# A change to a kernel

A Trainium2 kernel in Tile. Each change is traced through the code before it is run; then its result is given, and at the end why.

## The inputs

From the reference program:

~~~python
D_MODEL = 1024
BATCH = 1
SEQ = 256
DEPTH = 2
GRID_W = 64
CTX_LEN = 256
EPS = 1e-6
N_MOD = 9
D_FF = 2816
CONV_A_W = 256
CONV_A_K = 3
SGU_W = 256
SGU_GROUPS = 4
SGU_GROUP_W = SGU_W // SGU_GROUPS
CHUNK = 128
DA_HEADS = 4
DA_HEAD_DIM = 64
DA_W = DA_HEADS * 2 * DA_HEAD_DIM
ROPE_BASE = 10000.0
ROPE_NF = DA_HEAD_DIM // 4
Q_BLOCK = 128
CONF_W = 256
CONF_K = 31
N_BRANCH = 4
A_OFF = 0
B_OFF = A_OFF + 3 * CONV_A_W
Q_OFF = B_OFF + 2 * SGU_W
K_OFF = Q_OFF + DA_W
V_OFF = K_OFF + DA_W
D_OFF = V_OFF + DA_W
G_OFF = D_OFF + 2 * CONF_W
IN_COLS = G_OFF + N_BRANCH * D_MODEL
kernel_name = "hybrid_gated_mixers_dit_block"
_drawn_inputs = setup_inputs
def setup_inputs(seed: int = 0) -> dict:
    key = jax.random.key(seed)
    ks = iter(jax.random.split(key, 32))
    def nrm(shape, scale):
        return scale * jax.random.normal(next(ks), shape, jnp.float32)
    L, D = DEPTH, D_MODEL
    return {
        "x": nrm((BATCH, SEQ, D), 1.0),
        "c": nrm((BATCH, D), 1.0),
        "ctx": nrm((BATCH, CTX_LEN, D), 1.0),
        "c_ctx": nrm((D,), 1.0),
        "w_ada": nrm((L, D, N_MOD * D), 0.5 * D ** -0.5),
        "b_ada": nrm((L, N_MOD * D), 0.02),
        "norm_g": 1.0 + nrm((L, 3, D), 0.02),
        "ffn1_w1": nrm((L, D, D_FF), D ** -0.5),
        "ffn1_w3": nrm((L, D, D_FF), D ** -0.5),
        "ffn1_w2": nrm((L, D_FF, D), D_FF ** -0.5),
        "ffn2_w1": nrm((L, D, D_FF), D ** -0.5),
        "ffn2_w3": nrm((L, D, D_FF), D ** -0.5),
        "ffn2_w2": nrm((L, D_FF, D), D_FF ** -0.5),
        "w_in": nrm((L, D, IN_COLS), D ** -0.5),
        "conv_a_w": nrm((L, CONV_A_K, CONV_A_W), CONV_A_K ** -0.5),
        "w_a_out": nrm((L, CONV_A_W, D), CONV_A_W ** -0.5),
        "sgu_w": nrm((L, SGU_GROUPS, CHUNK, CHUNK), CHUNK ** -0.5),
        "sgu_b": nrm((L, SGU_GROUPS, CHUNK), 0.02),
        "w_b_out": nrm((L, SGU_W, D), SGU_W ** -0.5),
        "lam_p": nrm((L, 4, DA_HEAD_DIM), 0.1),
        "subln_g": 1.0 + nrm((L, 2 * DA_HEAD_DIM), 0.02),
        "w_c_out": nrm((L, DA_W, D), DA_W ** -0.5),
        "conf_dw": nrm((L, CONF_K, CONF_W), CONF_K ** -0.5),
        "conf_db": nrm((L, CONF_W), 0.02),
        "conf_ln_g": 1.0 + nrm((L, CONF_W), 0.02),
        "conf_ln_b": nrm((L, CONF_W), 0.02),
        "w_d_out": nrm((L, CONF_W, D), CONF_W ** -0.5),
        "w_o": nrm((L, D, D), D ** -0.5),
        "final_g": 1.0 + nrm((D,), 0.02),
    }
def setup_inputs(seed=0):
    import zlib
    import numpy as np
    out = dict(_drawn_inputs(seed))
    spreads = {}
    factors = {'norm_g': 4.042,
     'sgu_b': 41.232,
     'lam_p': 8.0,
     'subln_g': 64.0,
     'conf_db': 55.934,
     'conf_ln_g': 64.0,
     'conf_ln_b': 64.0,
     'final_g': 7.633}
    for name, (base, spread) in spreads.items():
        noise = np.random.default_rng([zlib.crc32(name.encode()), seed]).standard_normal(out[name].shape)
        drawn = base * np.exp(spread * noise) if base else spread * noise
        out[name] = jnp.asarray(drawn.astype(out[name].dtype))
    for name, factor in factors.items():
        out[name] = (out[name] * factor).astype(out[name].dtype)
    return out
~~~

## The kernel

This version passes the check below. Parts that the changes do not touch are left out, as marked.

~~~python
import itertools
from contextlib import ExitStack
import numpy as np
import concourse.bass as bass
import concourse.tile as tile
from concourse import mybir
from concourse._compat import with_exitstack
from concourse.masks import make_identity
F32 = mybir.dt.float32
F32R = mybir.dt.float32r
BF16 = mybir.dt.bfloat16
I32 = mybir.dt.int32
AF = mybir.ActivationFunctionType
ALU = mybir.AluOpType
PSUM = bass.MemoryType.PSUM
P = 128
D = 1024
KD = D // P
SEQ = 256
T = 2 * SEQ
DEPTH = 2
D_FF = 2816
KF = D_FF // P
CW = 256
CONF_K = 31
PAD = CONF_K // 2
HEADS = 4
EPS = 1e-6
NRAW, NW, NA = 6, 3, 36
NMM, NT2 = 3, 5
AHEAD, KEEP_LATE, ADA_LATE = 33, 200, 100
BACK, FRONT = 4, 3
JOIN = 2
HK = 3
DLAG = 2
LAG = 2
WARM = 20
LOADS = 3
ADA_FROM = 3
CONV = {1: 10, 2: 12}
SUBS = ((0, 8), (8, 16), (16, 22))
GC = float(np.sqrt(2.0 / np.pi))
LAM_INIT = [0.8 - 0.6 * float(np.exp(-0.3 * l)) for l in range(DEPTH)]
X_ = slice(0, SEQ)
C_ = slice(SEQ, T)
ALL = slice(0, T)
def f32(ap):
    return ap.bitcast(F32)
@with_exitstack
def backbone(ctx: ExitStack, tc: tile.TileContext, a: dict, out: bass.AP):
    nc = tc.nc
    pin = [False]
    class Engine:
        def __init__(self, e):
            self.e = e
        def __getattr__(self, name):
            f = getattr(self.e, name)
            if not pin[0]:
                return f
            def g(*x, **y):
                return tc.keep_in_program_order(f(*x, **y))
            return g
    V, S, G, PE, SP = (Engine(e) for e in (nc.vector, nc.scalar, nc.gpsimd, nc.tensor, nc.sync))
    cst = ctx.enter_context(tc.tile_pool(name="cst", bufs=1))
    act = ctx.enter_context(tc.tile_pool(name="act", bufs=1))
    wts = ctx.enter_context(tc.tile_pool(name="wts", bufs=1))
    tmp = ctx.enter_context(tc.tile_pool(name="tmp", bufs=1))
    sml = ctx.enter_context(tc.tile_pool(name="sml", bufs=1))
    psm = ctx.enter_context(tc.tile_pool(name="psm", bufs=NMM, space=PSUM))
    psx = ctx.enter_context(tc.tile_pool(name="psx", bufs=7 - NMM, space=PSUM))
    pst = ctx.enter_context(tc.tile_pool(name="pst", bufs=1, space=PSUM))
    n_ = [0]
    def nm(s):
        n_[0] += 1
        return f"{s}_{n_[0]}"
    def T2(dt=F32, tag="t2", bufs=NT2):
        return tmp.tile([P, T] if dt is not BF16 else [P, 2, T], dt, tag=tag, bufs=bufs, name=nm(tag))
    def A2(dt=F32R):
        return act.tile([P, T], dt, tag="a2", bufs=NA, name=nm("a2"))
    def HL(n):
        if 2 * n > T:
            return A2(), A2()
        t = A2()
        return t[:, :n], t[:, n:2 * n]
    def small(shape, dt=F32, tag="s", bufs=4):
        return sml.tile(shape, dt, tag=tag, bufs=bufs, name=nm(tag))
    def pmm():
        return psm.tile([P, T], F32, tag="mm", name=nm("mm"))
    def pax():
        return psx.tile([P, T], F32, tag="ax", name=nm("ax"))
    def pstat():
        return pst.tile([P, T], F32, tag="st", name=nm("st"))
    mhalf = cst.tile([P, 4], F32, name="mhalf")
    G.memset(mhalf, -0.5)
    s32 = cst.tile([P, KD, 32], F32, name="s32")
    G.memset(s32, 0.0)
    ident = cst.tile([P, P], F32, name="ident")
    make_identity(nc, ident)
    ones = cst.tile([P, 1], F32, name="ones")
    G.memset(ones, 1.0)
    cs = cst.tile([P, KD, 2], F32, name="cs")
    SP.dma_start(cs, a["cs"])
    XS = [act.tile([P, KD, SEQ], F32, tag=f"X{s}", bufs=1, name=f"X{s}") for s in range(2)]
    for s in range(2):
        for k in range(0, KD, KD // 2):
            SP.dma_start(XS[s][:, k:k + KD // 2, :], a["xT"][s][:, k:k + KD // 2, :])
    def X(m, c):
        return XS[c.start // SEQ][:, m, :]
    late = []
    def cload(name, shape, now=False):
        t = cst.tile(shape, F32, name=f"c_{name}")
        if now:
            G.dma_start(t, a[name])
        else:
            late.append((t, a[name]))
        return t
    b_ada = cload("b_ada", [P, DEPTH, 72, 2], True)
    norm_g = cload("norm_g", [P, DEPTH, 3, KD, 2], True)
    final_g = cload("final_g", [P, KD])
    rope = cload("rope", [P, 2, SEQ])
    conv_a = cload("conv_a", [P, DEPTH, 2, 3])
    conf_dw = cload("conf_dw", [P, DEPTH, 2, CONF_K])
    conf_v = cload("conf_v", [P, DEPTH, 3, 2])
    subln = cload("subln", [P, DEPTH])
    th = small([P, KD, 2], tag="sc")
    S.activation(th, cs, AF.Tanh, scale=0.5)
    V.tensor_scalar(th, th, 0.5, 0.5, ALU.mult, ALU.add)
    V.tensor_tensor(s32[:, :, 0:2], th, cs, ALU.mult)
    s_b = cst.tile([P, 2, D], F32, name="s_b")
    def late_loads():
        SP.dma_start(s_b, a["cs_b"])
        for t, src in late + list(zip(sgu_b, (a["sgu_b"][l] for l in range(DEPTH)))):
            SP.dma_start(t, src)
    def silu_b():
        for s in range(2):
            for o in range(0, D, T):
                th = T2()
                S.activation(th, s_b[:, s, o:o + T], AF.Tanh, scale=0.5)
                V.tensor_scalar(th, th, 0.5, 0.5, ALU.mult, ALU.add)
                V.tensor_tensor(s_b[:, s, o:o + T], th, s_b[:, s, o:o + T], ALU.mult)
    sgu_b = [cst.tile([P, 2, P], F32, name=f"sgub{l}") for l in range(DEPTH)]
    nlam = cst.tile([P, DEPTH], F32, name="nlam")
    sg = cst.tile([P, DEPTH], F32, name="sg")
    def constants():
        pin[0] = True
        lam_p = T2().rearrange("p (l i d) -> p l i d", l=DEPTH, i=4)
        G.dma_start(lam_p, a["lam_p"])
        lt = T2()[:, :DEPTH * 128].rearrange("p (l i d) -> p l i d", l=DEPTH, i=2)
        V.tensor_tensor(lt, lam_p[:, :, 0::2, :], lam_p[:, :, 1::2, :], ALU.mult)
        ls = small([P, DEPTH, 2], tag="ls", bufs=1)
        V.tensor_reduce(ls, lt, mybir.AxisListType.X, ALU.add)
        S.activation(ls, ls, AF.Exp)
        V.tensor_tensor(nlam, ls[:, :, 1], ls[:, :, 0], ALU.subtract)
        for l in range(DEPTH):
            V.tensor_scalar(nlam[:, l:l + 1], nlam[:, l:l + 1], -LAM_INIT[l], None, ALU.add)
            V.tensor_scalar(sg[:, l:l + 1], subln[:, l:l + 1], 1 - LAM_INIT[l], None, ALU.mult)
        pin[0] = False
    mods = [cst.tile([P, 72, 2], F32, name=f"mod{l}") for l in range(DEPTH)]
    nrm_a = [[cst.tile([P, KD, 2], F32, name=f"na{l}{i}") for i in range(3)] for l in range(DEPTH)]
    nrm_b = lambda l, i: mods[l][:, 3 * i * KD:(3 * i + 1) * KD, :]
    gate = [[cst.tile([P, KD, 2], F32, name=f"gt{l}{i}") for i in range(3)] for l in range(DEPTH)]
    def raw_load(src, n, ahead=AHEAD):
        r = wts.tile([P, 1024], F32, tag="raw", bufs=NRAW, name=nm("raw"))
        with tc.high_priority(offset=ahead):
            SP.dma_start(r[:, :n], src)
        return r
    class Weights(list):
        wide = 1024
    def split_to(hi, lo, r, o, n, prio=AHEAD, eng=None):
        with tc.high_priority(offset=prio):
            S.copy(hi[:, :n], r[:, o:o + n])
            step = T if eng is None else SEQ
            for q in range(0, n, step):
                e = min(n, q + step)
                (eng or V).tensor_tensor(lo[:, q:e], r[:, o + q:o + e], f32(hi[:, q:e]), ALU.subtract)
        return hi, lo
    def split(r, o, n, eng=None, prio=AHEAD):
        hi = wts.tile([P, 1024], F32R, tag="whi", bufs=NW, name=nm("whi"))
        lo = wts.tile([P, 1024], F32R, tag="wlo", bufs=NW, name=nm("wlo"))
        return Weights([split_to(hi, lo, r, o, n, prio, eng)])
    kept = {}
    def half_tiles(r, prio):
        w = Weights(split_to(A2(), A2(), r, x, T, prio) for x in range(0, 1024, T))
        w.wide = T
        return w
    def keep(key, src, n=2048):
        for o in range(0, n, 1024):
            r = raw_load(src[:, o:o + 1024], 1024)
            kept.setdefault(key, []).append(half_tiles(r, -KEEP_LATE))
    def pair(key, src, pinned=False):
        if key in kept:
            return kept[key]
        rs = [raw_load(src[:, o:o + 1024], 1024) for o in (0, 1024)]
        pin[0] = pinned
        ws = [split(r, 0, 1024) for r in rs]
        pin[0] = False
        return ws
    def mm3(ps, lhs, rhs, start, stop):
        (lh, ll), (rh, rl) = lhs, rhs
        PE.matmul(ps, lh, rh, start=start, stop=False)
        PE.matmul(ps, lh, rl, start=False, stop=False)
        PE.matmul(ps, ll, rh, start=False, stop=stop)
    def wk(w, k, n=P):
        i, o = divmod(k * n, w.wide)
        return tuple(x[:, o:o + n] for x in w[i])
    def cols(t, c):
        return t[0][:, c], t[1][:, c]
    def mods_ready(l, j, k):
        i, what = divmod(j, 3)
        v = mods[l][:, j * KD + k.start:j * KD + k.stop, :]
        if what == 1:
            V.scalar_tensor_tensor(nrm_a[l][i][:, k, :], v, 1.0, norm_g[:, l, i, k, :], ALU.add, ALU.mult)
        elif what == 2:
            V.tensor_scalar(gate[l][i][:, k, :], v, 1.0 if i == 1 else 0.25, None, ALU.mult)
    def ada_steps(l, js):
        for j in js:
            for k in range(KD):
                m = j * KD + k
                r = raw_load(a["w_ada"][l, m // 2][:, m % 2 * D:(m % 2 + 1) * D], D)
                with tc.high_priority(offset=-ADA_LATE):
                    for s in range(2):
                        junk = T2(BF16)
                        V.tensor_tensor_reduce(out=junk.rearrange("p a b -> p (a b)"),
                                               in0=r, in1=s_b[:, s, :], scale=1.0,
                                               scalar=0.0, op0=ALU.mult, op1=ALU.add,
                                               accum_out=mods[l][:, m, s:s + 1])
                yield
            v = mods[l][:, j * KD:(j + 1) * KD, :]
            V.tensor_tensor(v, v, b_ada[:, l, j * KD:(j + 1) * KD, :], ALU.add)
            mods_ready(l, j, slice(0, KD))
    def first_load(k):
        r = [A2(F32) for _ in range(4)]
        for x in range(4):
            SP.dma_start(r[x], a["w_ada0"][k][:, x * T:(x + 1) * T])
        return r, raw_load(a["ffn_a0"][k], 768, 0)
    def ada_first(k, r):
        ps = pax()
# ... lines 238 to 252 left out
        mods_ready(0, 1, slice(k, k + 1))
    def rsqrt(v, n):
        y = small([P, n], tag=f"ry{n}")
        G.tensor_tensor(y, v, mhalf[:, :n], ALU.pow)
        return y
    def bcast(ps, col):
        PE.matmul(ps, col.to_broadcast([P, P]), ident, start=True, stop=True)
    sq_acc = {}
    def square_in(m, c):
        key = c.start
        if key not in sq_acc:
            sq_acc[key] = tmp.tile([P, SEQ], F32, tag="ssq", bufs=2, name=nm("ssq"))
            S.activation(sq_acc[key], X(m, c), AF.Square)
            return
        sq = T2()
# ... lines 268 to 272 left out
    rms_out = []
    def rms(c, acc=None):
        if acc is None:
            acc = sq_acc.pop(c.start)
        nt = (c.stop - c.start) // P
        ps = pstat()
        for t in range(nt):
            PE.matmul(ps[:, t:t + 1], acc[:, t * P:(t + 1) * P], ones, start=True, stop=True)
        v = small([P, nt], tag="ms")
        V.tensor_scalar(v, ps[:, :nt], 1.0 / D, EPS, ALU.mult, ALU.add)
        y = rsqrt(v, nt)
        yield
        pb = pax()
        for t in range(nt):
            bcast(pb[:, t * P:(t + 1) * P], y[:, t:t + 1])
        rms_out.append(pb[:, :nt * P])
    def modulate(l, i, c, h, rb, k):
        s = c.start // SEQ
        t = T2()
        V.scalar_tensor_tensor(t[:, c], X(k, c), nrm_a[l][i][:, k, s:s + 1], rb, ALU.mult, ALU.mult)
        yield
        b = nrm_b(l, i)[:, k, s:s + 1]
        S.activation(h[k][0][:, c], t[:, c], AF.Identity, bias=b)
        V.scalar_tensor_tensor(h[k][1][:, c], t[:, c], b, f32(h[k][0][:, c]), ALU.add, ALU.subtract)
    def modulated(l, i, c, h):
        yield from rms(c)
        rb = rms_out.pop()
        for k in range(KD):
            for _ in modulate(l, i, c, h, rb, k):
                pass
            if k % HK == HK - 1:
                yield
    def h_tiles():
        return [tuple(act.tile([P, T], F32R, tag=f"h{x}", bufs=KD, name=nm("h" + x)) for x in "hl")
                for k in range(KD)]
    def residual(m, ps, l, i, c):
        for s in range(c.start // SEQ, c.stop // SEQ):
            xs = slice(s * SEQ, (s + 1) * SEQ)
            V.scalar_tensor_tensor(X(m, xs), ps[:, s * SEQ - c.start:(s + 1) * SEQ - c.start],
                                   gate[l][i][:, m, s:s + 1], X(m, xs), ALU.mult, ALU.add)
    def together(ws, h, cc):
        m = cc.stop - cc.start
        qs = [pmm() for _ in ws]
        for k in range(len(h)):
            for q, w in zip(qs, ws):
                mm3(q[:, :m], wk(w, k), cols(h[k], cc), k == 0, k == len(h) - 1)
        return qs
    def halves(c):
        return [slice(o, o + SEQ) for o in range(c.start, c.stop, SEQ)]
    pend = []
    def later(g):
        pend.append(g)
        return g
    def tick():
        for g in list(pend):
            try:
                next(g)
            except StopIteration:
                pend.remove(g)
    def settle(g):
        while g in pend:
            try:
                next(g)
            except StopIteration:
                pend.remove(g)
    def order(ms, c, front=0, back=0):
        if c.stop - c.start == SEQ:
            return [(m, c, True) for m in ms]
        x, y = halves(c)
        f, b = ms[:front], ms[len(ms) - back:]
        def apart(one):
            return [(m, x, True) for m in one] + [(m, y, m != one[-1]) for m in one[::-1]]
        return apart(f) + [(m, c, True) for m in ms[front:len(ms) - back]] + apart(b)
    class Norms:
        def __init__(self, l, i):
            self.l, self.i, self.h, self.g = l, i, None, {}
            self.left = {0: KD, SEQ: KD}
        def add(self, m, c):
            for hh in halves(c):
                square_in(m, hh)
                self.left[hh.start] -= 1
                if not self.left[hh.start]:
                    self.g[hh.start] = later(self.make(hh))
        def make(self, hh):
            self.h = self.h or h_tiles()
            return modulated(self.l, self.i, hh, self.h)
        def need(self, c):
            for hh in halves(c):
                if hh.start in self.g:
                    settle(self.g[hh.start])
            return self.h
    class Final(Norms):
        def __init__(self):
            self.h, self.g, self.left = None, {}, {0: KD}
            self.xg = [A2(F32).rearrange("p (k t) -> p k t", k=2) for _ in range(KD // 2)]
        def make(self, c):
            yield from rms(c)
            rb = rms_out.pop()
            for o in range(0, KD, 2):
                t = T2().rearrange("p (k t) -> p k t", k=2)
                V.tensor_tensor(t, self.xg[o // 2], rb.unsqueeze(1).to_broadcast([P, 2, SEQ]), ALU.mult)
                (SP if o % 4 else S).dma_start(out[:, o:o + 2, :], t)
        def add(self, m, c):
            super().add(m, c)
            S.mul(self.xg[m // 2][:, m % 2, :], X(m, c), final_g[:, m:m + 1])
    def swiglu(ps, g, cc):
        m = cc.stop - cc.start
        t = T2()
        S.activation(t[:, :m], ps[0][:, :m], AF.Tanh, scale=0.5)
        u = T2()
        V.scalar_tensor_tensor(u[:, :m], t[:, :m], 1.0, ps[0][:, :m], ALU.add, ALU.mult)
        V.tensor_tensor(u[:, :m], u[:, :m], ps[1][:, :m], ALU.mult)
        S.copy(g[0][:, cc], u[:, :m])
        V.tensor_tensor(g[1][:, cc], u[:, :m], f32(g[0][:, cc]), ALU.subtract)
    def ffn(l, f, src, c, nxt, ada=(), first=None, ahead=()):
        i = 2 * f
        pre = {}
        ada = iter(ada)
        for lo_j, hi_j in SUBS:
            g = {}
            js = list(range(lo_j, hi_j))
            if lo_j == 0 and first is not None:
                g = first()
                js = js[len(g):]
            g.update({j: HL(c.stop - c.start) for j in js})
            for j, cc, fresh in order(js, c, front=FRONT if lo_j == 0 and first is None else 0):
                h = src.need(cc)
                if c == X_ and lo_j == j == 0:
                    pre[2] = pair(None, a["ffn_a"][l, f, 2], True)
                if fresh:
                    w = pre.pop(j) if j in pre else pair(("ffn", j), a["ffn_a"][l, f, j])
                m = cc.stop - cc.start
                if lo_j == 0 and j < 2:
                    ps = together(w, h, cc)
                else:
                    ps = []
                    for y in range(2):
                        ps += together(w[y:y + 1], h, cc)
                        if first is not None or j >= ADA_FROM or lo_j:
                            next(ada, None)
                swiglu(ps, g[j], cc)
                if kept and cc.stop == c.stop and j == (0 if c == ALL else 1):
                    kept.clear()
                tick()
                if hi_j == KF and j >= hi_j - len(ahead):
                    ahead[j - hi_j]()
            nk = hi_j - lo_j
            last = hi_j == KF
            ws = {}
            qs = {}
            for n, (m, cc, fresh) in enumerate(order(list(range(KD)), c, back=BACK if last else 0)):
                for x in (range(JOIN) if n == 0 else (m,) if n >= JOIN and fresh else ()):
                    r = raw_load(a["ffn_b"][l, f, x][:, lo_j * P:hi_j * P], nk * P)
                    ws[x] = split(r, 0, nk * P)
                if n == 0:
                    qs = dict(enumerate(together([ws[x] for x in range(JOIN)], [g[lo_j + k] for k in range(nk)], cc)))
                q = qs.pop(m) if m in qs else together([ws[m]], [g[lo_j + k] for k in range(nk)], cc)[0]
                residual(m, q, l, i, cc)
                if last:
                    nxt.add(m, cc)
                else:
                    next(ada, None)
                tick()
        for _ in ada:
            pass
    def to_hl(src, n=T):
        hi, lo = HL(n)
        S.copy(hi[:, :n], src)
        V.tensor_tensor(lo[:, :n], src, f32(hi[:, :n]), ALU.subtract)
        return hi, lo
    def mix(l, nrm, c, nxt, ahead=()):
        n = c.stop - c.start
        ns = n // SEQ
        nt = n // P
        halves_c = halves(c)
        h = nrm.need(X_)
        W = SEQ + 2 * PAD
        def v3(x):
            return x[:, :n].rearrange("p (s t) -> p s t", t=SEQ)
        def feat(w, cc=c):
            return together([w], nrm.need(cc), cc)[0]
        def half(src, i):
            r = raw_load(src[:, 1024 * i:1024 * (i + 1)], 1024)
            return split(r, 0, 1024)
        cos, sin = rope[:, 0, :], rope[:, 1, :]
        swap = list(range(16, 32)) + list(range(16))
        def rotary(f, ps):
            S.copy(f, ps)
            rot = T2()
            V.stream_shuffle(rot[:, X_], f, swap)
            V.tensor_tensor(rot[:, X_], rot[:, X_], sin, ALU.mult)
            G.tensor_tensor(f, f, cos, ALU.mult)
            V.tensor_tensor(f, rot[:, X_], f, ALU.add)
        class Head:
            def __init__(self, hd):
                self.hd = hd
                self.q = HL(n)
                self.k = (A2(), A2())
                self.of = A2(F32)
            def put(self, dst, ps, cc):
                if cc.start == 0:
                    f = T2()
                    rotary(f[:, X_], ps[:, X_])
                    self.parts(dst, f[:, X_], X_)
                if cc.stop == T:
                    self.parts(dst, ps[:, C_.start - cc.start:C_.stop - cc.start], C_)
            def parts(self, dst, f, cc):
                S.copy(dst[0][:, cc], f)
                V.tensor_tensor(dst[1][:, cc], f, f32(dst[0][:, cc]), ALU.subtract)
            def put_q(self, ps, cc):
                self.put(self.q, ps, cc)
            def put_k(self, ps, cc):
                self.put(self.k, ps, cc)
        heads = {}
        def qk_fill(hd):
            src = a["w_qk"][l, hd]
            w = pair(None, src)
            heads[hd] = H = Head(hd)
            H.put_q(feat(w[0]), c)
            yield
            H.put_k(feat(w[1], ALL), ALL)
            yield
# ... lines 495 to 525 left out
        on = [None] * HEADS
# ... lines 527 to 589 left out
        def gelu2(dst, ps, m):
            s1 = T2()
            S.activation(s1[:, :m], ps, AF.Square)
            V.scalar_tensor_tensor(s1[:, :m], s1[:, :m], 1 / 0.044715, ps, ALU.add, ALU.mult)
            S.activation(s1[:, :m], s1[:, :m], AF.Tanh, scale=0.044715 * GC)
            V.scalar_tensor_tensor(dst, s1[:, :m], 1.0, ps, ALU.add, ALU.mult)
        def ln_stats(z, mv, t2):
            for t in range(2):
                st = small([P, 6], tag="bn")
                V.bn_stats(st, z[:, t * 256:(t + 1) * 256])
                V.bn_aggr(mv[:, 2 * t2 + t, :], st)
        def ln_apply(zs, mv, eps):
            vr = small([P, nt], tag="ms")
            V.tensor_scalar(vr, mv[:, :, 1], eps, None, ALU.add)
            rs = rsqrt(vr, nt)
            for t in range(nt):
                zz = zs[t // 2][:, (t % 2) * 256:(t % 2 + 1) * 256]
                V.tensor_scalar(zz, zz, mv[:, t, 0:1], rs[:, t:t + 1], ALU.subtract, ALU.mult)
        vn, u2, yb = [], [], []
# ... lines 609 to 629 left out
        def u_fill():
            w = pair(None, a["w_bu"][l])
            for ct in range(2):
                q = feat(w[ct])
                u2.append(A2(F32))
                gelu2(u2[ct][:, :n], q[:, :n], n)
                yield
        def spatial():
            ws = ws_[0]
            sb = sgu_b[l]
            for ct in range(2):
                sf = T2()
                for t2 in range(nt // 2):
                    ps = pax()
                    for t in range(2):
                        mm3(ps[:, t * 256:(t + 1) * 256],
                            cols(vn[t2], slice(t * 256 + ct * P, t * 256 + (ct + 1) * P)),
                            wk(ws, ct, 256), True, True)
                    for g in range(2):
                        rows = slice(64 * g, 64 * g + 64)
                        src = ps[rows].rearrange("p (t x) -> p t x", t=2)[:, :, g * P:(g + 1) * P]
                        dst = sf[rows, t2 * 256:(t2 + 1) * 256].rearrange("p (t x) -> p t x", t=2)
                        V.tensor_tensor(dst, src, sb[rows, ct:ct + 1, :].to_broadcast([64, 2, P]), ALU.add)
                V.scalar_tensor_tensor(sf[:, :n], sf[:, :n], 0.5, u2[ct][:, :n], ALU.mult, ALU.mult)
                yb.append(to_hl(sf[:, :n], n))
                yield
# ... lines 656 to 661 left out
        accs, yd = [], []
        def padded():
            pd = tmp.tile([P, 2, W], F32, tag="pad", bufs=2, name=nm("pad"))
            G.memset(pd, 0.0)
            return pd
        def d_fill():
            for ct in range(2):
                w = pair(None, a["w_d"][l, ct])
                pa = feat(w[0])
                yield
                pb = feat(w[1])
                t = T2()
                S.activation(t[:, :n], pb[:, :n], AF.Tanh, scale=0.5)
                pd = padded()
                V.scalar_tensor_tensor(pd[:, :ns, PAD:PAD + SEQ], v3(t), 1.0, v3(pa), ALU.add, ALU.mult)
                accs.append(A2(F32))
                taps.append(taps_of(pd, v3(accs[ct]), ct))
                yield
        taps, done = [], []
        def taps_of(pd, acc, ct):
            for j in range(CONF_K):
                src = pd[:, :ns, j:j + SEQ]
                if j == 0:
                    V.tensor_scalar(acc, src, dwh[:, ct, 0:1], conf_v[:, l, 0, ct:ct + 1], ALU.mult, ALU.add)
                else:
                    V.scalar_tensor_tensor(acc, src, dwh[:, ct, j:j + 1], acc, ALU.mult, ALU.add)
                yield
        def convolve(m):
            for _ in range(m):
                while taps and next(taps[0], taps) is taps:
                    taps.pop(0)
        def conf_norm():
            mv = small([P, nt, 2], tag="mv", bufs=2)
            zts = []
            for t2 in range(nt // 2):
                pt = pax()
                for t in range(2):
                    for ct in range(2):
                        tt = 2 * t2 + t
                        PE.transpose(pt[:, t * 256 + ct * P:t * 256 + (ct + 1) * P],
                                     accs[ct][:, tt * P:(tt + 1) * P], ident)
                z = A2(F32)
                S.copy(z, pt)
                ln_stats(z, mv, t2)
                zts.append(z)
            ln_apply(zts, mv, EPS)
            yield
            for ct in range(2):
                pt = pax()
                for tt in range(nt):
                    PE.transpose(pt[:, tt * P:(tt + 1) * P],
                                 zts[tt // 2][:, (tt % 2) * 256 + ct * P:(tt % 2) * 256 + (ct + 1) * P], ident)
                t = T2()
                S.activation(t[:, :n], pt[:, :n], AF.Tanh, bias=gb[:, 1, ct:ct + 1], scale=gb[:, 0, ct:ct + 1])
                y = T2()
                S.activation(y[:, :n], pt[:, :n], AF.Identity, bias=gb[:, 1, ct:ct + 1], scale=gb[:, 0, ct:ct + 1])
                V.scalar_tensor_tensor(y[:, :n], t[:, :n], 1.0, y[:, :n], ALU.add, ALU.mult)
                yd.append(to_hl(y[:, :n], n))
                yield
        ya = []
        def a_fill():
            for ct in range(2):
                w = pair(None, a["w_a"][l, ct])
                pc = feat(w[0])
                cg = T2()
                S.copy(cg[:, :n], pc[:, :n])
                yield
                px = feat(w[1])
                pd = padded()
                V.tensor_tensor(pd[:, :ns, 1:1 + SEQ], v3(cg), v3(px), ALU.mult)
                acc = A2(F32)
                av = v3(acc)
                V.tensor_scalar(av, pd[:, :ns, 0:SEQ], conv_a[:, l, ct, 0:1], None, ALU.mult)
                for j in (1, 2):
                    V.scalar_tensor_tensor(av, pd[:, :ns, j:j + SEQ], conv_a[:, l, ct, j:j + 1], av,
                                           ALU.mult, ALU.add)
                yield
                pg = feat(half(a["w_a"][l, 2], ct))
                V.tensor_tensor(acc[:, :n], acc[:, :n], pg[:, :n], ALU.mult)
                ya.append(to_hl(acc[:, :n], n))
                yield
        begin()
        others = itertools.chain(v_fill(), u_fill(), a_fill())
        per = 1 if ns == 2 else 2
        for hd in range(HEADS):
            H = heads[hd]
            fill = qk_fill(hd + 1) if hd < HEADS - 1 else iter(())
            for s in range(ns):
                at = [(A2(), A2()) for _ in range(2 if s == 0 else 1)]
                es = small([P, 2], tag="es", bufs=6)
                for qt in range(2):
                    later(unit(H, s, qt, at, es))
                    tick()
                    for _ in range(per):
                        if next(fill, fill) is fill:
                            next(others, None)
        for _ in others:
            tick()
        later(spatial())
        for _ in d_fill():
            tick()
        def gate_of(w):
            q = feat(w)
            t = A2(F32)
            S.activation(t[:, :n], q[:, :n], AF.Tanh, scale=0.5)
            tick()
            return t
        def gated(w, kk, ys, t, tot):
            q = pax()
            for k, y in enumerate(ys):
                mm3(q[:, :n], wk(w, kk + k), cols(y, slice(0, n)), k == 0, k == len(ys) - 1)
            V.scalar_tensor_tensor(t[:, :n], t[:, :n], 1.0, q[:, :n], ALU.add, ALU.mult)
            if tot is not None:
                V.tensor_tensor(t[:, :n], t[:, :n], tot[:, :n], ALU.add)
            return t
        tots = []
        for m in range(KD):
            w = pair(None, a["w_g"][l, m][:, 0:2048])
            ts = [gate_of(w[0]), gate_of(w[1])]
            convolve(CONV[ns])
            ts.append(gate_of(half(a["w_g"][l, m], 2)))
            if m == 0:
                while len(pend):
                    tick()
            w = half(a["w_out"][l, m], 0)
            tot = None
            for b, ys in enumerate((ya, yb, on)):
                tot = gated(w, 2 * b, ys, ts[b], tot)
            tots.append(tot)
            if not taps and not done:
                done.append(later(conf_norm()))
        convolve(2 * CONF_K)
        if not done:
            done.append(later(conf_norm()))
        merged = []
        ts = []
        ahead = list(ahead)
        dos = []
        for m in range(KD + DLAG):
            if ns == 1 and m in (1, 3):
                dos.append(half_tiles(raw_load(a["w_do"][l, len(dos)], 1024), AHEAD))
            if m < KD:
                ts.append(gate_of(half(a["w_g"][l, m], 3)))
            if m == DLAG - 1:
                settle(done[0])
            m -= DLAG
            if m < 0:
# ... lines 809 to 820 left out
        ws = {}
# ... lines 822 to 833 left out
    def pair_of(k, c):
        return XS[c.start // SEQ][:, k:k + 2, :].rearrange("p k t -> p (k t)")
    def root(st):
        v = small([P, 2], tag="ms")
        V.tensor_scalar(v, st[:, :2], 1.0 / D, EPS, ALU.mult, ALU.add)
        return rsqrt(v, 2)
    def first():
# ... lines 841 to 843 left out
        for _ in range(WARM):
            PE.matmul(warm[:, :P], ident, ident, start=True, stop=True)
        ys = []
# ... lines 847 to 866 left out
        for y, c in zip(ys, (X_, C_)):
            for t in range(2):
                bcast(pb[:, c.start + t * P:c.start + (t + 1) * P], y[:, t:t + 1])
        rb = [pb[:, c] for c in (X_, C_)]
        ps = [pmm() for _ in range(3)] + [pax() for _ in range(2)] + [pstat()]
        def ready(k):
            parts = [modulate(0, 0, c, n0.h, rb[c.start // SEQ], k) for c in (X_, C_)]
            for g in parts:
                next(g)
            w = split(loads[k][1], 0, 768, G)
            for g in parts:
                next(g, None)
            return w
        w = ready(0)
        for k in range(KD):
            if k + LOADS < KD:
                loads.append(first_load(k + LOADS))
            elif k + LOADS == KD:
                late_loads()
            steps = [lambda j=j: mm3(ps[j], wk(w, j), n0.h[k], k == 0, k == KD - 1) for j in range(6)]
            if k < KD - 1:
                ada = ada_first(k + 1, loads[k + 1][0])
                steps.insert(0, lambda: next(ada))
                steps.insert(2 if k else 3, lambda: next(ada, None))
            for f in steps:
                f()
            if k < KD - 1:
                w = ready(k + 1)
        pin[0] = False
        g = {j: (A2(), A2()) for j in range(3)}
        for j in range(3):
            swiglu(ps[2 * j:2 * j + 2], g[j], ALL)
        silu_b()
        constants()
        return g
    def for_ffn(l, f):
        return [lambda j=j: keep(("ffn", j), a["ffn_a"][l, f, j]) for j in range(2)]
    def for_mix(l):
        return [lambda: keep("qk", a["w_qk"][l, 0])] + [
            lambda b=b: keep(("v", b), a["w_v"][l][:, 2048 * b:2048 * (b + 1)]) for b in range(2)]
    n1, n2 = Norms(0, 1), Norms(0, 2)
    ffn(0, 0, n0, ALL, n1, ada_steps(0, range(2, 9)), first, for_mix(0))
    mix(0, n1, ALL, n2, for_ffn(0, 1))
    n3 = Norms(1, 0)
    ffn(0, 1, n2, ALL, n3, ada_steps(1, range(6)), None, for_ffn(1, 0))
    n4 = Norms(1, 1)
    ffn(1, 0, n3, ALL, n4, ada_steps(1, range(6, 9)), None, for_mix(1))
    n5 = Norms(1, 2)
    mix(1, n4, X_, n5, for_ffn(1, 1))
    fin = Final()
    ffn(1, 1, n5, X_, fin)
    fin.need(X_)
def _layout(i):
    f = lambda x: np.ascontiguousarray(x, dtype=np.float32)
    L = DEPTH
    g = {}
    cat = np.concatenate([i["x"][0], i["ctx"][0]], axis=0)
    g["xT"] = f(cat.T.reshape(KD, P, 2, SEQ).transpose(2, 1, 0, 3))
    g["cs"] = f(np.stack([i["c"][0], i["c_ctx"]], -1).reshape(KD, P, 2).transpose(1, 0, 2))
    def kp(w, n):
        *b, K, M = w.shape
        w = w.reshape(*b, K // P, P, M // n, n)
        nb = len(b)
        w = np.moveaxis(w, (nb + 2, nb + 1), (nb, nb + 1))
        return w.reshape(*b, M // n, P, K // P * n)
    g["cs_b"] = f(np.broadcast_to(np.stack([i["c"][0], i["c_ctx"]]), (P, 2, D)))
    wa = i["w_ada"].reshape(L, KD, P, 9216)
    g["w_ada0"] = f(wa[0, ..., :2048].reshape(KD, P, 2, KD, P).transpose(3, 1, 0, 2, 4).reshape(KD, P, 2048))
    g["w_ada"] = f(i["w_ada"].transpose(0, 2, 1).reshape(L, 36, 2, P, D).transpose(0, 1, 3, 2, 4).reshape(L, 36, P, 2 * D))
    twice = lambda x: np.repeat(x[..., None], 2, axis=-1)
    g["b_ada"] = f(twice(i["b_ada"].reshape(L, 72, P).transpose(2, 0, 1)))
    g["norm_g"] = f(twice(i["norm_g"].reshape(L, 3, KD, P).transpose(3, 0, 1, 2)))
    g["final_g"] = f(i["final_g"].reshape(KD, P).T)
    g["ffn_a"] = f(np.stack([np.concatenate([kp(i[f"ffn{k}_w1"], P), kp(i[f"ffn{k}_w3"], P)], -1)
                             for k in (1, 2)], 1))
    g["ffn_a0"] = f(np.stack([i["ffn1_w1"][0, :, :384].reshape(KD, P, 3, P),
                              i["ffn1_w3"][0, :, :384].reshape(KD, P, 3, P)], 3).reshape(KD, P, 768))
    g["ffn_b"] = f(np.stack([kp(i[f"ffn{k}_w2"], P) for k in (1, 2)], 1))
    w = i["w_in"]
    t = kp(w, P)
    two = lambda x, y: np.concatenate([t[:, x], t[:, y]], -1)
    g["w_a"] = f(np.stack([two(2, 4), two(3, 5), two(0, 1)], 1))
    g["w_bu"] = f(two(6, 7))
    g["w_bv"] = f(kp(w[..., 1024:1280], 256)[:, 0])
    g["w_qk"] = f(np.stack([two(10 + j, 14 + j) for j in range(HEADS)], 1))
    g["w_v"] = f(kp(w[..., 2304:2816], 512)[:, 0])
    g["w_d"] = f(np.stack([two(22, 24), two(23, 25)], 1))
    g["w_g"] = f(np.concatenate([t[:, 26 + 8 * b:34 + 8 * b] for b in range(4)], -1))
    g["w_out"] = f(np.concatenate([kp(i[n], P) for n in ("w_a_out", "w_b_out", "w_c_out")], -1))
    d = kp(i["w_d_out"], P)
    g["w_do"] = f(np.concatenate([d[:, x::4] for x in range(4)], -1))
    g["w_o"] = f(kp(i["w_o"], P))
    g["sgu_wT"] = f(i["sgu_w"].transpose(0, 3, 1, 2).reshape(L, P, 512))
    g["sgu_b"] = f(np.repeat(i["sgu_b"].reshape(L, 2, 2, 1, P), 64, axis=3).reshape(L, 2, P, P).transpose(0, 2, 1, 3))
    g["conv_a"] = f(i["conv_a_w"].reshape(L, 3, 2, P).transpose(3, 0, 2, 1))
    g["conf_dw"] = f(i["conf_dw"].reshape(L, CONF_K, 2, P).transpose(3, 0, 2, 1))
    g["conf_v"] = f(np.stack([i["conf_db"], i["conf_ln_g"], i["conf_ln_b"]], 1).reshape(L, 3, 2, P).transpose(3, 0, 1, 2))
    g["subln"] = f(i["subln_g"].T)
    g["lam_p"] = f(np.broadcast_to(i["lam_p"], (P, L, 4, 64)))
    tok = np.arange(SEQ)
    inv = (10000.0 ** (-np.arange(16, dtype=np.float32) / np.float32(16))).astype(np.float32)
    d = np.arange(P) % 64
    pos = np.where((d // 32 == 0)[:, None], (tok // 64)[None], (tok % 64)[None]).astype(np.float32)
    ang = (pos * inv[d % 16][:, None]).astype(np.float32)
    sign = np.where((d % 32) // 16 == 0, -1.0, 1.0).astype(np.float32)[:, None]
    g["rope"] = f(np.stack([np.cos(ang), np.sin(ang) * sign], 1))
    return g
def kernel(**inputs):
    import concourse.bacc as bacc
    from concourse.bass_utils import run_bass_kernel_spmd
    nc = bacc.Bacc("TRN2", target_bir_lowering=False, num_devices=1)
    arrays = _layout({k: np.asarray(v) for k, v in inputs.items()})
    aps = {k: nc.dram_tensor(f"in_{k}", v.shape, F32, kind="ExternalInput").ap() for k, v in arrays.items()}
    out = nc.dram_tensor("out_xT", (P, KD, SEQ), F32, kind="ExternalOutput").ap()
    with tile.TileContext(nc) as tc:
        backbone(tc, aps, out)
    r = run_bass_kernel_spmd(nc, [{f"in_{k}": v for k, v in arrays.items()}], core_ids=[0])
    o = r.results[0]["out_xT"].reshape(P, KD, SEQ)
    return np.ascontiguousarray(o.transpose(2, 1, 0)).reshape(1, SEQ, D)
~~~

## The check

Each version is built for the chip and then run in the instruction-level simulator with its race detector on. The run must end, and the outputs must be finite and agree with the reference within bounds. A version can fail by a data race, a semaphore race, a deadlock, NaN or inf, wrong values, a read of memory that it has not written, or a refusal by the build. The simulator fills memory that was never written with NaN and refuses most reads of bytes that still belong to an earlier tile. Tile gives a tile its slot at its first write; tiles of one tag take their slots in the order in which the code first writes them, while other ready work may be reordered; a deadlock over slots is found when the kernel is built.

## Change 1, to the kernel above

~~~diff
--- before.py
+++ after.py
@@ -116,7 +116,6 @@
         return t
     b_ada = cload("b_ada", [P, DEPTH, 72, 2], True)
     norm_g = cload("norm_g", [P, DEPTH, 3, KD, 2], True)
-    final_g = cload("final_g", [P, KD])
     rope = cload("rope", [P, 2, SEQ])
     conv_a = cload("conv_a", [P, DEPTH, 2, 3])
     conf_dw = cload("conf_dw", [P, DEPTH, 2, CONF_K])
@@ -361,20 +360,6 @@
                 if hh.start in self.g:
                     settle(self.g[hh.start])
             return self.h
-    class Final(Norms):
-        def __init__(self):
-            self.h, self.g, self.left = None, {}, {0: KD}
-            self.xg = [A2(F32).rearrange("p (k t) -> p k t", k=2) for _ in range(KD // 2)]
-        def make(self, c):
-            yield from rms(c)
-            rb = rms_out.pop()
-            for o in range(0, KD, 2):
-                t = T2().rearrange("p (k t) -> p k t", k=2)
-                V.tensor_tensor(t, self.xg[o // 2], rb.unsqueeze(1).to_broadcast([P, 2, SEQ]), ALU.mult)
-                (SP if o % 4 else S).dma_start(out[:, o:o + 2, :], t)
-        def add(self, m, c):
-            super().add(m, c)
-            S.mul(self.xg[m // 2][:, m % 2, :], X(m, c), final_g[:, m:m + 1])
     def swiglu(ps, g, cc):
         m = cc.stop - cc.start
         t = T2()
@@ -440,6 +425,122 @@
         S.copy(hi[:, :n], src)
         V.tensor_tensor(lo[:, :n], src, f32(hi[:, :n]), ALU.subtract)
         return hi, lo
+    halfs = (slice(0, T), slice(T, D))
+    def tok(t):
+        return slice(t * P, (t + 1) * P)
+    def part(x, o, n=P):
+        return tuple(y[:, o:o + n] for y in x)
+    def columns(src, i, n=2):
+        return split(raw_load(src[:, 1024 * i:1024 * i + n * T], n * T), 0, n * T)
+    def sweep(src, lhs, evac, nk=KD, held=2):
+        ps = [pmm(), pmm()]
+        n = nk // 2
+        def one(w, i, t):
+            for k in (2 * i, 2 * i + 1):
+                mm3(ps[t], lhs(k, t), wk(w, k % 2, T), k == 0, k == nk - 1)
+        for i in range(n - held):
+            w = columns(src, i)
+            for t in range(2):
+                one(w, i, t)
+        if held > 2:
+            ws = [half_tiles(raw_load(src[:, 1024 * i:1024 * (i + 1)], 1024), AHEAD) for i in range(n - held, n)]
+        else:
+            ws = [columns(src, i) for i in range(n - held, n)]
+        for t in range(2):
+            for i, w in zip(range(n - held, n), ws):
+                one(w, i, t)
+            evac(t, ps[t])
+            tick()
+    def spread(cols_):
+        o = [A2(F32), A2(F32)]
+        for hf in range(2):
+            q = pax()
+            for k in range(4):
+                bcast(q[:, k * P:(k + 1) * P], cols_[:, 4 * hf + k, 0:1])
+            S.copy(o[hf], q)
+        return o
+    class Rows:
+        def __init__(self):
+            self.x = XS[1].rearrange("p k t -> p (k t)").rearrange("p (t f) -> p t f", t=2)
+            self.ss = [[small([P, 1], tag="ss", bufs=8) for _ in range(2)] for _ in range(2)]
+        def turn(self):
+            for t in range(2):
+                for hf in range(2):
+                    q = pax()
+                    for k in range(4):
+                        PE.transpose(q[:, k * P:(k + 1) * P], XS[0][:, 4 * hf + k, tok(t)], ident)
+                    S.copy(self.x[:, t, halfs[hf]], q)
+                    yield
+        def add(self, t, hf, ps, g):
+            u = T2()
+            V.tensor_tensor(u, ps, g[hf], ALU.mult)
+            x = self.x[:, t, halfs[hf]]
+            V.tensor_tensor(x, x, u, ALU.add)
+            sq = T2()
+            S.activation(sq, x, AF.Square, accum_out=self.ss[t][hf])
+            if hf == 0:
+                V.tensor_scalar(self.ss[t][0], self.ss[t][0], D * EPS, None, ALU.add)
+        def root(self, t):
+            v = small([P, 1], tag="ms1")
+            V.tensor_scalar(v, self.ss[t][1], self.ss[t][0], 1.0 / D, ALU.add, ALU.mult)
+            return rsqrt(v, 1)
+    def renorm(rows, t, l, i, h):
+        y = rows.root(t)
+        xs = []
+        for hf in range(2):
+            xs.append(A2(F32))
+            V.tensor_scalar(xs[hf], rows.x[:, t, halfs[hf]], y, None, ALU.mult)
+        yield
+        for hf in range(2):
+            q = pax()
+            for k in range(4):
+                PE.transpose(q[:, k * P:(k + 1) * P], xs[hf][:, k * P:(k + 1) * P], ident)
+            u = T2()
+            hi, lo = h[t][hf]
+            for k in range(4):
+                c = slice(k * P, (k + 1) * P)
+                m, b = nrm_a[l][i][:, 4 * hf + k, 0:1], nrm_b(l, i)[:, 4 * hf + k, 0:1]
+                S.activation(hi[:, c], q[:, c], AF.Identity, bias=b, scale=m)
+                V.tensor_scalar(u[:, c], q[:, c], m, b, ALU.mult, ALU.add)
+            V.tensor_tensor(lo, u, f32(hi), ALU.subtract)
+    def ffn_rows(rows, h, g2, fg, fin):
+        g = []
+        def hidden(us):
+            q = pax()
+            for j in range(2):
+                for t in range(2):
+                    PE.transpose(q[:, j * SEQ + t * P:j * SEQ + (t + 1) * P], us[t][:, j * P:(j + 1) * P], ident)
+            g.append((A2(), A2()))
+            hi, lo = g[-1]
+            S.copy(hi, q)
+            V.tensor_tensor(lo, q, f32(hi), ALU.subtract)
+            yield
+        def late_hidden(us):
+            yield
+            yield from hidden(us)
+        def lhs(k, t):
+            return part(h[t][k // 4], k % 4 * P)
+        for j in range(KF // 2):
+            us = []
+            def evac(t, ps):
+                e = T2()
+                S.activation(e[:, :SEQ], ps[:, :SEQ], AF.Tanh, scale=0.5)
+                u = T2()
+                V.scalar_tensor_tensor(u[:, :SEQ], e[:, :SEQ], 1.0, ps[:, :SEQ], ALU.add, ALU.mult)
+                V.tensor_tensor(u[:, :SEQ], u[:, :SEQ], ps[:, SEQ:], ALU.mult)
+                us.append(u)
+                if t:
+                    later(late_hidden(us))
+            sweep(a["ffn_r"][j], lhs, evac, held=2 if j else 4)
+        while pend:
+            tick()
+        def ghs(k, t):
+            return part(g[k // 2], k % 2 * SEQ + t * P)
+        for hf in range(2):
+            def evac(t, ps, hf=hf):
+                rows.add(t, hf, ps, g2)
+                fin(t, hf)
+            sweep(a["ffn_s"][hf], ghs, evac, KF)
     def mix(l, nrm, c, nxt, ahead=()):
         n = c.stop - c.start
         ns = n // SEQ
@@ -760,6 +861,77 @@
         later(spatial())
         for _ in d_fill():
             tick()
+        def rows_end(rows):
+            def lhs(k, t):
+                return cols(h[k], tok(t))
+            def outs(w, ys, t, gt, tot):
+                q = pax()
+                for k, y in enumerate(ys):
+                    mm3(q, cols(y, tok(t)), wk(w, k, T), k == 0, k == len(ys) - 1)
+                V.scalar_tensor_tensor(gt, gt, 1.0, q, ALU.add, ALU.mult)
+                if tot is not None:
+                    V.tensor_tensor(gt, gt, tot, ALU.add)
+                return gt
+            def gates(b, hf):
+                gt = [A2(F32), A2(F32)]
+                sweep(a["w_gr"][2 * b + hf], lhs,
+                      lambda t, ps: S.activation(gt[t], ps, AF.Tanh, scale=0.5))
+                return gt
+            turn = rows.turn()
+            tots = []
+            for hf in range(2):
+                tot = [None, None]
+                for b in range(3):
+                    gt = gates(b, hf)
+                    convolve(CONV[1])
+                    if hf == b == 0:
+                        while len(pend):
+                            tick()
+                    ys = (ya, yb, on)[b]
+                    src = a["w_outr"][hf, b]
+                    w = Weights(columns(src, i)[0] for i in range(len(ys) // 2))
+                    tot = [outs(w, ys, t, gt[t], tot[t]) for t in range(2)]
+                    next(turn, None)
+                tots.append(tot)
+            convolve(2 * CONF_K)
+            done = later(conf_norm())
+            g3 = [gates(3, hf) for hf in range(2)]
+            settle(done)
+            merged = {}
+            g1 = spread(gate[l][1])
+            rows.h = h2 = [[tuple(act.tile([P, T], F32R, tag=f"h{x}", bufs=KD, name=nm("h" + x)) for x in "hl")
+                            for _ in range(2)] for _ in range(2)]
+            def merge(hf):
+                for m in range(4 * hf, 4 * hf + 4, 2):
+                    q = pax()
+                    for x in range(2):
+                        for t in range(2):
+                            PE.transpose(q[:, x * SEQ + t * P:x * SEQ + (t + 1) * P],
+                                         tots[hf][t][:, (m % 4 + x) * P:(m % 4 + x + 1) * P], ident)
+                    hi, lo = A2(), A2()
+                    S.activation(hi, q, AF.Copy, scale=0.5)
+                    V.scalar_tensor_tensor(lo, q, 0.5, f32(hi), ALU.mult, ALU.subtract)
+                    for x in range(2):
+                        merged[m + x] = part((hi, lo), x * SEQ, SEQ)
+            for hf in range(2):
+                w = columns(a["w_dor"][hf], 0)
+                for t in range(2):
+                    tots[hf][t] = outs(w, yd, t, g3[hf][t], tots[hf][t])
+            for hf in range(2):
+                merge(hf)
+            def mhs(k, t):
+                return part(merged[k], t * P)
+            def evac(hf):
+                def f(t, ps):
+                    rows.add(t, hf, ps, g1)
+                    if hf:
+                        later(renorm(rows, t, 1, 2, h2))
+                return f
+            sweep(a["w_or"][0], mhs, evac(0), held=0)
+            sweep(a["w_or"][1], mhs, evac(1), held=4)
+        if ns == 1:
+            rows_end(nxt)
+            return
         def gate_of(w):
             q = feat(w)
             t = A2(F32)
@@ -911,11 +1083,25 @@
     ffn(0, 1, n2, ALL, n3, ada_steps(1, range(6)), None, for_ffn(1, 0))
     n4 = Norms(1, 1)
     ffn(1, 0, n3, ALL, n4, ada_steps(1, range(6, 9)), None, for_mix(1))
-    n5 = Norms(1, 2)
-    mix(1, n4, X_, n5, for_ffn(1, 1))
-    fin = Final()
-    ffn(1, 1, n5, X_, fin)
-    fin.need(X_)
+    rows = Rows()
+    mix(1, n4, X_, rows)
+    g2 = spread(gate[1][2])
+    fg = [A2(F32), A2(F32)]
+    for hf in range(2):
+        SP.dma_start(fg[hf], a["final_r"][:, halfs[hf]])
+    xg = [A2(F32), A2(F32)]
+    def fin(t, hf):
+        x = rows.x[:, t, halfs[hf]]
+        if hf == 0:
+            G.tensor_tensor(xg[t], x, fg[0], ALU.mult)
+            return
+        y = rows.root(t)
+        o = [A2(F32), A2(F32)]
+        V.scalar_tensor_tensor(o[1], x, y, fg[1], ALU.mult, ALU.mult)
+        SP.dma_start(out[t][:, halfs[1]], o[1])
+        S.mul(o[0], xg[t], y)
+        S.dma_start(out[t][:, halfs[0]], o[0])
+    ffn_rows(rows, rows.h, g2, fg, fin)
 def _layout(i):
     f = lambda x: np.ascontiguousarray(x, dtype=np.float32)
     L = DEPTH
@@ -936,7 +1122,7 @@
     twice = lambda x: np.repeat(x[..., None], 2, axis=-1)
     g["b_ada"] = f(twice(i["b_ada"].reshape(L, 72, P).transpose(2, 0, 1)))
     g["norm_g"] = f(twice(i["norm_g"].reshape(L, 3, KD, P).transpose(3, 0, 1, 2)))
-    g["final_g"] = f(i["final_g"].reshape(KD, P).T)
+    g["final_r"] = f(np.broadcast_to(i["final_g"], (P, D)))
     g["ffn_a"] = f(np.stack([np.concatenate([kp(i[f"ffn{k}_w1"], P), kp(i[f"ffn{k}_w3"], P)], -1)
                              for k in (1, 2)], 1))
     g["ffn_a0"] = f(np.stack([i["ffn1_w1"][0, :, :384].reshape(KD, P, 3, P),
@@ -956,6 +1142,14 @@
     d = kp(i["w_d_out"], P)
     g["w_do"] = f(np.concatenate([d[:, x::4] for x in range(4)], -1))
     g["w_o"] = f(kp(i["w_o"], P))
+    g["w_gr"] = f(kp(w[1, :, 3328:], T))
+    g["w_outr"] = f(np.stack([np.pad(kp(i[n][1], T), ((0, 0), (0, 0), (0, 2048 - i[n].shape[1] * 4)))
+                              for n in ("w_a_out", "w_b_out", "w_c_out")], 1))
+    g["w_dor"] = f(kp(i["w_d_out"][1], T))
+    g["w_or"] = f(kp(i["w_o"][1], T))
+    g["ffn_r"] = f(np.concatenate([kp(i[f"ffn2_{n}"][1], SEQ).reshape(KF // 2, P, KD, SEQ) for n in ("w1", "w3")], -1)
+                   .reshape(KF // 2, P, KD * T))
+    g["ffn_s"] = f(kp(i["ffn2_w2"][1], T))
     g["sgu_wT"] = f(i["sgu_w"].transpose(0, 3, 1, 2).reshape(L, P, 512))
     g["sgu_b"] = f(np.repeat(i["sgu_b"].reshape(L, 2, 2, 1, P), 64, axis=3).reshape(L, 2, P, P).transpose(0, 2, 1, 3))
     g["conv_a"] = f(i["conv_a_w"].reshape(L, 3, 2, P).transpose(3, 0, 2, 1))
@@ -977,9 +1171,8 @@
     nc = bacc.Bacc("TRN2", target_bir_lowering=False, num_devices=1)
     arrays = _layout({k: np.asarray(v) for k, v in inputs.items()})
     aps = {k: nc.dram_tensor(f"in_{k}", v.shape, F32, kind="ExternalInput").ap() for k, v in arrays.items()}
-    out = nc.dram_tensor("out_xT", (P, KD, SEQ), F32, kind="ExternalOutput").ap()
+    out = nc.dram_tensor("out_x", (2, P, D), F32, kind="ExternalOutput").ap()
     with tile.TileContext(nc) as tc:
         backbone(tc, aps, out)
     r = run_bass_kernel_spmd(nc, [{f"in_{k}": v for k, v in arrays.items()}], core_ids=[0])
-    o = r.results[0]["out_xT"].reshape(P, KD, SEQ)
-    return np.ascontiguousarray(o.transpose(2, 1, 0)).reshape(1, SEQ, D)
+    return np.ascontiguousarray(r.results[0]["out_x"]).reshape(1, SEQ, D)
~~~

### Trace

1. Hunks in order.
 - `final_g` constant (32 B per partition) and class `Final` go.
 - New helpers: `tok`, `part`, `columns` (tags raw, whi, wlo), `sweep` (two `pmm` banks), `spread` (`pax`, two A2), `Rows` (XS[1], tag "ss"), `renorm` (tags a2, t2, ms1, ry1), `ffn_rows`.
 - `rows_end` inside `mix`, with `if ns == 1: rows_end(nxt); return`; it writes new h tiles, merged A2 tiles and XS[1].
 - The driver builds `rows`, `g2`, `fg`, `xg`, `fin`.
 - `_layout` gains final_r, w_gr, w_outr, w_dor, w_or, ffn_r, ffn_s; the output becomes (2, P, D).

2. Layouts. G_OFF is 768+512+512+512+512+512 = 3328, so `w[1, :, 3328:]` is 1024 x 4096.
 - `kp(.., T)` gives (8, 128, 4096), with k at 512 columns each. `2 * b + hf` picks branch b, half hf.
 - `columns(src, i)` takes 1024 columns, k = 2i and 2i+1; `wk(w, k % 2, T)` gives offset 0 or 512. For `half_tiles`, wide is 512, so index k%2 and offset 0.
 - w_outr pads 1024 to 2048 for K=256 and by 0 for K=512, and stacks to (2, 3, 128, 2048). `len(ys)//2` is 1, 1, 2 loads.
 - ffn_r is (11, 128, 8, 512) flattened, w1 in 0:256 and w3 in 256:512, as `evac` reads it.
 - ffn_s is (2, 128, 22*512). The indices agree.

3. Is every accumulation group opened and closed once? For nk=8, held=2: i=0,1 feed both banks, k=0 starts; then per t, i=2,3 end with k=7 stop. For held=0 all four i run in the first loop, `ws` is empty and evac follows the stop. For held=4 the first loop is empty. For nk=22, i=0..8 then 9,10. The two groups are two `pmm` tiles, hence different banks; the PSUM page of the Trainium skill says a first matmul clears bits only over its own bank and quadrants. Holds.

4. XS[1] is reused for token rows. `rearrange` makes 8*256 = 2048 elements into t=2 by 1024. Who still wants the context stream? n4's C_ modulate reads `X(k, c)`; printed residuals after that belong to mix 1, which is X_ only and now ends in `rows_end`. `feat(w[1], ALL)` has already settled the C_ norm through `need`. The tile is the same tile, so Tile orders the overwrite after those reads. `turn` has four steps and six `next(turn, None)` calls, so all four (t, hf) blocks are written before any `rows.add`. Each transposes XS[0] features 4hf..4hf+3 into columns 512hf.

5. Gates and branches. After `while len(pend): tick()` at hf=b=0, yb and `on` are filled before `outs`. For n=256, `HL` packs hi and lo into one tile and `cols(y, tok(t))` is 128 wide. Taps: 6*10 = 60, then `convolve(62)` exhausts both 31-step generators before `conf_norm` is queued. `settle(done)` precedes the reads of yd. The two `outs` rounds take the d branch last, giving the same sum. The writes of `on` are partly left out; their use here matches `gated`.

6. Merge. tots[hf][t] is tokens by 512 features; transposes place block m%4+x at x*256+t*128. hi is 0.5*q, lo is 0.5*q-hi, and `part(merged[k], t*P)` recovers tokens of block t. The scalar engine and vector engine read one bank; Tile serialises the pair. Closed.

7. h2 slots. Tag h has 8 buffers per kind and mix's h holds them all. h2's first writes come in `renorm`, after the last gate sweep `g3` has read h. The old tiles' readers are all earlier, so four of each are releasable.

8. Is h[1] read before it is written? renorm for t=0: the first half runs at the tick after evac(0), the second at the tick after evac(1). renorm for t=1 gets only its first half inside the w_or[1] sweep. ffn_rows j=0 uses held=4, so matmuls of t=0 touch only h[0]; evac(0), then `tick()`, runs renorm t=1's second half, and only afterwards does `one(.., 1)` read h[1]. Had held been 2 here, t=1 would be read first. `held=2 if j else 4` closes it.

9. Sums of squares. `accum_out` writes ss[t][hf]; the hf=0 one gets D*EPS added; root gives (ss1+ss0)/D, so mean plus EPS, once. In the FFN the cells are written again after renorm's root reads, which are earlier in code on the same tiles. Whether the scalar engine's `accum_out` replaces an old cell value is not spelled out in the printed code; the Trainium skill says it sums the results along the free dimension in the engine's accumulator, and nothing there makes the SBUF cell an input. `rsqrt(v, 1)` uses `mhalf[:, :1]`, which exists.

10. A2 slots, 36 in all. At w_or[1]: merged 8, g1 2, half tiles 16, xs 4, then g2 2 and fg 2: 34. The FFN's 16 half tiles wait for w_or's readers, which are earlier. Later: g 11 pairs = 22, g2 2, fg 2, xg 2, o at most 4: 32. xg and o are first written late, so `tile()` early costs nothing.

11. t2, five slots. `late_hidden` delays transposes until after evac(j+1, 0), so u(j,0), u(j,1), e, u(j+1,0) are live: four. For j=0 one renorm `u` comes between, but its readers do not depend on later tiles. The transposes of `us` depend on no later t2 tile either, so no cycle forms. `hidden` appends g in j order, and `while pend: tick()` completes all 11 before `ghs`. With NW=3, two held weights plus one fit; NRAW=6 covers four held loads.

12. Space. Growth is ss 8*32, ms1 4*32, ry1 4*32 minus 32: 480 B. Visible bytes: a2 73728, h 32768, raw 24576, whi and wlo 24576, X 16384, t2 10240, ssq 2048, pad 4608, s_b 8192: 197120, plus roughly 11 KB of constants and smalls against about 212,800. The exact total depends on left-out tiles and cannot be formed; no printed line makes it overflow.

13. Operands. GpSimd's new `tensor_tensor` has x, fg[0] and xg, all SBUF. `add` has one PSUM input. `renorm`'s two pointer scalars are both fp32. DMAs touch only SBUF and DRAM. `spread` broadcasts col[j] along tokens by the identity. The gate factor 0.25 meets the doubled silu; 1.0 meets the 0.5 in merge.

14. Output. `out[t]` is [128, 1024]; both halves are written for t=0,1. fg arrives by DMA before `fin` reads it, and xg[t] is written at hf=0 before `S.mul` at hf=1. The host reshape is token-major, as expected. Ada steps 5, 6, 7, 8 of layer 1 are complete by the end of ffn(1,0), so gate[1][1], nrm_a[1][2] and gate[1][2] exist.

15. No fault was found. The riskiest access is the first sweep's read of h[1], closed by held=4 with the tick after evac(0). Residual doubt lies in SBUF space and the left-out lines. A pass is forecast.

Verdict before the run: it passes the check (chance of passing: 80 in 100).

### Result

The version passed the check. It also gave the right result on a Trainium2 chip.

## Why change 1 passed

A near version deadlocked:

~~~text
DeadlockException: Deadlock detected!
Tile whi_3221_16505 (needed by I-16507, InstTensorCopy from kernel.py::170) is waiting for a slot of tag 'whi' of pool 'wts' (bufs=3); all of that tag's slots are held by whi_3212_16484, whi_3215_16491, whi_3218_16498.
Tile raw_3257_16704 (needed by I-16705, InstDMACopy from kernel.py::164) is waiting for a slot of tag 'raw' of pool 'wts' (bufs=6); all of that tag's slots are held by raw_3220_16503, raw_3233_16600, raw_3236_16607, raw_3239_16614, raw_3242_16621, raw_3254_16697.
If the tiles on a line above must be live at the same time, raise bufs= for their tag or give some of them another tag.
  line 1172, in kernel: with tile.TileContext(nc) as tc:
~~~

From that version to this one:

~~~diff
--- before.py
+++ after.py
@@ -433,5 +433,5 @@
     def columns(src, i, n=2):
         return split(raw_load(src[:, 1024 * i:1024 * i + n * T], n * T), 0, n * T)
-    def sweep(src, lhs, evac, nk=KD, held=4):
+    def sweep(src, lhs, evac, nk=KD, held=2):
         ps = [pmm(), pmm()]
         n = nk // 2
@@ -443,5 +443,8 @@
             for t in range(2):
                 one(w, i, t)
-        ws = [columns(src, i) for i in range(n - held, n)]
+        if held > 2:
+            ws = [half_tiles(raw_load(src[:, 1024 * i:1024 * (i + 1)], 1024), AHEAD) for i in range(n - held, n)]
+        else:
+            ws = [columns(src, i) for i in range(n - held, n)]
         for t in range(2):
             for i, w in zip(range(n - held, n), ws):
@@ -529,5 +532,5 @@
                 if t:
                     later(late_hidden(us))
-            sweep(a["ffn_r"][j], lhs, evac)
+            sweep(a["ffn_r"][j], lhs, evac, held=2 if j else 4)
         while pend:
             tick()
@@ -926,5 +929,5 @@
                 return f
             sweep(a["w_or"][0], mhs, evac(0), held=0)
-            sweep(a["w_or"][1], mhs, evac(1))
+            sweep(a["w_or"][1], mhs, evac(1), held=4)
         if ns == 1:
             rows_end(nxt)
~~~

The easiest break is weight slots in the first `ffn_rows` sweep. `NW` is 3, yet `held=4` keeps four weights until t=1 has read them. The line that holds is `ws = [half_tiles(raw_load(` under `if held > 2`: those 16 tiles come from "a2" (36 slots), leaving whi and wlo free. `held=2 if j else 4` keeps other FFN sweeps to two.

The near version took four through `columns`. Its message shows that: whi_3221 waits while whi_3212, whi_3215 and whi_3218 hold all three slots, and raw_3220, its unsplit source, holds a raw slot. Later loads fill the other five, so raw_3257 waits too.

The name gaps likely place this at j=0. Ten names lie between wlo_3222 and raw_3233: four from `evac`, four from `renorm`'s second half, two `pmm`. The next sweep's nine fit `hidden`.

There the cycle likely closes so: weight 0 is freed only by its t=1 matmul, which reads h[1]. h[1] needs `renorm`'s `u`, first written after evac(0)'s t2 tiles, and evac(0) needs weight 3. The rule, no more live tiles than `bufs`, comes from the message; the first-write order from the check's terms.

The trace in hindsight. The forecast was right. Step 8 rightly closes the h[1] read with `held=4` and the tick after evac(0), but the near version had both and deadlocked. Step 11 came near the slot risk with "two held weights plus one fit" but did not test four held weights against `NW=3`, nor say why `half_tiles` is used; step 10 only counted those 16 tiles.

Step 11 is false in "For j=0 one renorm `u` comes between": `u = T2()` stands inside `for hf in range(2)`, so there are two.

The pass settles the doubts on SBUF space in step 12 and `on` in step 5, which rested on left-out lines, and on `accum_out` in step 9, which rested on what the instruction does.

To carry over. When a loop holds weights across two passes, count the live tiles against the tag's `bufs`, and check whether the second pass needs data produced only after the first pass's evacuation.
